# A change to a kernel

A Trainium2 kernel in raw Bass. Each change is traced through the code before it is run; then its result is given, and at the end why.

## The inputs

From the reference program:

~~~python
D_MODEL = 1024
BATCH = 1
SEQ = 512
DEPTH = 1
GRID_W = 64
CTX_LEN = 256
D_MIX = D_MODEL
EPS = 1e-6
ML_W = D_MIX // 2
ML_HEADS = 4
ML_DH = ML_W // ML_HEADS
ML_CHUNK = 64
CONV_W = 3
ML_COLS = 4 * ML_W + 4 * ML_HEADS
RW_W = D_MIX - ML_W
RW_DH = 64
RW_HEADS = RW_W // RW_DH
RW_LORA_W = 64
RW_LORA_A = 64
RW_LORA_G = 160
RW_LN_EPS = 64e-5
RW_COLS = 3 * RW_W + 2 * RW_LORA_W + 2 * RW_LORA_A + RW_LORA_G
RW_SPLITS = (RW_W, 2 * RW_W, 3 * RW_W, 3 * RW_W + 2 * RW_LORA_W, 3 * RW_W + 2 * RW_LORA_W + 2 * RW_LORA_A)
P_IN = ML_COLS + RW_COLS
N_EXPERTS = 16
EC_FACTOR = 2
D_EXPERT = 2816
kernel_name = "hybrid_mlstm_rwkv7_ecmoe_dit"
F32 = jnp.float32
_drawn_inputs = setup_inputs
def setup_inputs(seed: int = 0) -> dict:
    key = jax.random.key(seed)
    ks = iter(jax.random.split(key, 40))
    nrm = lambda shape, s: jax.random.normal(next(ks), shape, F32) * s
    L = DEPTH
    f_bias = jnp.linspace(3.0, 6.0, ML_HEADS, dtype=F32)
    zb = jnp.zeros((ML_HEADS,), F32)
    gate_base = jnp.concatenate([zb, f_bias, zb, f_bias])
    return {
        "x": nrm((BATCH, SEQ, D_MODEL), 1.0),
        "c": nrm((BATCH, D_MODEL), 1.0),
        "ctx": nrm((BATCH, CTX_LEN, D_MODEL), 1.0),
        "c_ctx": nrm((D_MODEL,), 1.0),
        "mod_w": nrm((L, D_MODEL, 6 * D_MODEL), 0.5 * D_MODEL ** -0.5),
        "mod_b": nrm((L, 6 * D_MODEL), 0.02),
        "norm1_g": 1.0 + nrm((L, D_MODEL), 0.05),
        "w_in": nrm((L, D_MODEL, P_IN), D_MODEL ** -0.5),
        "ml_conv_w": nrm((L, CONV_W, 2 * ML_W), CONV_W ** -0.5),
        "ml_conv_b": nrm((L, 2 * ML_W), 0.02),
        "ml_gate_b": gate_base + nrm((L, 4 * ML_HEADS), 0.1),
        "ml_norm_g": 1.0 + nrm((L, ML_W), 0.05),
        "rw_mu": jax.random.uniform(next(ks), (L, 2, RW_COLS), F32, 0.05, 0.45),
        "rw_w0": jnp.linspace(-6.0, 1.0, RW_W, dtype=F32) + nrm((L, 2, RW_W), 0.1),
        "rw_w_up": nrm((L, 2, RW_LORA_W, RW_W), 0.1 * RW_LORA_W ** -0.5),
        "rw_a0": nrm((L, 2, RW_W), 0.1),
        "rw_a_up": nrm((L, 2, RW_LORA_A, RW_W), 0.1 * RW_LORA_A ** -0.5),
        "rw_g_up": nrm((L, RW_LORA_G, RW_W), RW_LORA_G ** -0.5),
        "rw_k_k": 0.85 + nrm((L, RW_W), 0.05),
        "rw_k_a": 1.0 + nrm((L, RW_W), 0.05),
        "rw_r_k": nrm((L, RW_HEADS, RW_DH), 0.1),
        "rw_ln_g": 1.0 + nrm((L, RW_W), 0.05),
        "rw_ln_b": nrm((L, RW_W), 0.02),
        "w_out": nrm((L, D_MIX, D_MODEL), D_MIX ** -0.5),
        "norm2_g": 1.0 + nrm((L, D_MODEL), 0.05),
        "router_w": nrm((L, D_MODEL, N_EXPERTS), D_MODEL ** -0.5),
        "exp_w1": nrm((L, N_EXPERTS, D_MODEL, D_EXPERT), D_MODEL ** -0.5),
        "exp_w3": nrm((L, N_EXPERTS, D_MODEL, D_EXPERT), D_MODEL ** -0.5),
        "exp_w2": nrm((L, N_EXPERTS, D_EXPERT, D_MODEL), D_EXPERT ** -0.5),
        "final_g": 1.0 + nrm((D_MODEL,), 0.05),
    }
def setup_inputs(seed=0):
    import zlib
    import numpy as np
    out = dict(_drawn_inputs(seed))
    spreads = {}
    factors = {'mod_b': 3.11,
     'norm1_g': 4.067,
     'ml_conv_b': 64.0,
     'ml_norm_g': 7.904,
     'rw_w_up': 8.0,
     'rw_a0': 8.0,
     'rw_a_up': 8.0,
     'rw_k_k': 14.944,
     'rw_k_a': 4.091,
     'rw_ln_g': 7.755,
     'rw_ln_b': 64.0,
     'norm2_g': 5.322}
    for name, (base, spread) in spreads.items():
        noise = np.random.default_rng([zlib.crc32(name.encode()), seed]).standard_normal(out[name].shape)
        drawn = base * np.exp(spread * noise) if base else spread * noise
        out[name] = __import__('jax').numpy.asarray(drawn.astype(out[name].dtype))
    for name, factor in factors.items():
        out[name] = (out[name] * factor).astype(out[name].dtype)
    return out
~~~

## The kernel

This version passes the check below. Parts that the changes do not touch are left out, as marked.

~~~python
from contextlib import ExitStack
import concourse.bass as bass
from concourse import mybir
F32 = mybir.dt.float32
ALU = mybir.AluOpType
ACT = mybir.ActivationFunctionType
X = mybir.AxisListType.X
P = 128
D = 1024
KD = D // P
TL, TC = 512, 256
TT = TL + TC
NL, NC = TL // P, TC // P
GW = 64
GR = TL // GW
EPS = 1e-6
# ... lines 17 to 28 left out
VECS = {}
def _plan_vectors():
    for tile, names in enumerate((
        (("c", 8), ("c_ctx", 8), ("mod_b", 48), ("norm1_g", 8), ("norm2_g", 8), ("final_g", 8),
# ... lines 33 to 35 left out
    )):
        at = 0
        for name, n in names:
            VECS[name] = (tile, at, n)
            at += n
        assert at <= P
_plan_vectors()
class Space:
    def __init__(self, nc, ctx):
        self.nc, self.ctx, self.sems = nc, ctx, []
        ctx.callback(self.clear_sems)
    def sb(self, name, shape, dt=F32):
        return self.ctx.enter_context(self.nc.sbuf_tensor(name, shape, dt))
    def ps(self, name, shape, dt=F32):
        return self.ctx.enter_context(self.nc.psum_tensor(name, shape, dt))
# ... lines 51 to 67 left out
def front(nc, t, keep, ms, Q):
    with ExitStack() as ctx:
        m = Space(nc, ctx)
        SLOTS = 3
        ring = m.sb("w_ring", [P, SLOTS, KD * 512])
        vrow = m.sb("vec_rows", [P, 2, P])
        xt = m.sb("x_tokens", [P, NL + NC, D])
# ... lines 75 to 77 left out
        ss = m.sb("row_squares", [P, NL + NC])
        rt = m.sb("row_root", [P, NL + NC])
        rs = m.sb("row_rstd", [P, NL + NC])
        modl = m.sb("mod_latent", [P, 48])
        modc = m.sb("mod_context", [P, 16])
        s1 = m.sb("scale1", [P, 2, KD])
        bsrc = m.sb("bcast_source", [P, 44])
# ... lines 85 to 91 left out
        ps = m.ps("front_psum", [P, 8, 512])
        vec_in, x_in, gate_in, gbias_in = m.sem("vec_in"), m.sem("x_in"), m.sem("gate_in"), m.sem("gbias_in")
        ring_in = [m.sem(f"ring_in{i}") for i in range(SLOTS)]
        ring_used = m.sem("ring_used")
        vec_zero, ident_ok, vec_T, cols_ok = m.sem("vec_zero"), m.sem("ident_ok"), m.sem("vec_T"), m.sem("cols_ok")
        silu_ok, s1_ok, bsrc_ok, bT = m.sem("silu_ok"), m.sem("s1_ok"), m.sem("bsrc_ok"), m.sem("bT")
        sq_ok, root_ok, xs_ok = m.sem("sq_ok"), m.sem("root_ok"), m.sem("xs_ok")
        rstd_ok = m.sem("rstd_ok")
        xT_mm, xnl_ok, xnc_ok = m.sem("xT_mm"), m.sem("xnl_ok"), m.sem("xnc_ok")
        proj_mm, proj_out, staged = m.sem("proj_mm"), m.sem("proj_out"), m.sem("staged")
        wg_ok, dch, gch, fin, acc_done = m.sem("wg_ok"), m.sem("dve_chain"), m.sem("pool_chain"), m.sem("front_out"), m.sem("acc_done")
        act_chain = m.sem("act_chain")
        col = keep["col"]
        def cv(name, j=0, n=1):
            tile, at, _ = VECS[name]
            return col[:, tile, at + j:at + j + n]
# ... lines 108 to 125 stand in the diff
                last_of[task[2]] = i
        def has_ctx(kind, j):
            return kind in ("gate", "k") or (kind == "rw" and 4 <= j < 14)
        def two_banks(i):
            return 2 * (i % 3), 2 * (i % 3) + 1
        block = ctx.enter_context(nc.Block())
        @block.sync
        def _(sp):
            sp.wait_ge(vec_zero, 1)
            nvec = 0
            for name, (tile, at, n) in VECS.items():
                if name in ("mu_prev", "mu_next"):
                    j = 0 if name == "mu_prev" else 1
                    mu = t["rw_mu"][0, j]
                    sp.dma_start(vrow[at:at + 15, tile, :], mu[0:1920].rearrange("(r p) -> r p", p=P)).then_inc(vec_in, 16)
                    sp.dma_start(vrow[at + 15:at + 16, tile, 0:32], mu[1920:1952].rearrange("(r p) -> r p", r=1)).then_inc(vec_in, 16)
                    nvec += 2
                    continue
                src = {"c": lambda: t["c"][0], "c_ctx": lambda: t["c_ctx"], "final_g": lambda: t["final_g"]}.get(name, lambda: t[name][0])()
                if len(src.shape) == 2:
                    src = src.rearrange("a b -> (a b)")
# ... lines 147 to 165 stand in the diff
            link = Chain(g, gch)
            ident = keep["ident"]
# ... lines 168 to 183 stand in the diff
        @block.tensor
        def _(pe):
            ident = keep["ident"]
            pe.wait_ge(ident_ok, 1)
            pe.wait_ge(vec_in, 16 * NVEC)
            for i in range(2):
# ... lines 190 to 202 stand in the diff
                    pe.wait_ge(xnl_ok, k - 2)
                    pe.wait_ge(xnc_ok, k - 2)
                b0, b1 = two_banks(k)
                for i in range(NL + NC):
# ... lines 207 to 217 stand in the diff
                if kind == "gate":
                    pe.wait_ge(wg_ok, 2 + j)
                else:
                    pe.wait_ge(ring_in[n % SLOTS], 16 * (n // SLOTS + 1))
                if kind in "vo":
                    for k in range(KD):
                        lhs = xnl[:, k, j * P:(j + 1) * P] if j < NL else xnc[:, k, (j - NL) * P:(j - NL + 1) * P]
                        last = pe.matmul(ps[:, b0, :], lhs, slot(n)[:, k, :], start=(k == 0), stop=(k == KD - 1))
                else:
                    wsrc = wg if kind == "gate" else slot(n)
                    for k in range(KD):
                        last = pe.matmul(ps[0:w, b0, :], wsrc[:, k, c0:c0 + w], xnl[:, k, :], start=(k == 0), stop=(k == KD - 1))
                    if has_ctx(kind, j):
# ... lines 231 to 236 stand in the diff
            a.activation(csil[:, 0, :], cv("c", 0, 8), ACT.Silu)
            a.activation(csil[:, 1, :], cv("c_ctx", 0, 8), ACT.Silu).then_inc(silu_ok, 1)
            for i in range(NL + NC):
                a.wait_ge(x_in, 16 * (NL + NC))
# ... lines 241 to 246 stand in the diff
            for k in range(KD):
                a.wait_ge(xT_mm, k + 1)
                b0, b1 = two_banks(k)
                a.activation(xnc[:, k, :], ps[:, b1, 0:TC], ACT.Identity, scale=s1[:, 1, k:k + 1],
                             bias=modc[:, k:k + 1]).then_inc(xnc_ok, 1)
            nst, nac = 0, 0
            link = Chain(a, act_chain)
            for i, (kind, j, n, c0, w) in enumerate(tasks):
                b0, b1 = two_banks(i)
                if kind == "gate":
                    a.wait_ge(gbias_in, 16 * 4)
                    a.wait_ge(proj_mm, i + 1)
# ... lines 259 to 261 left out
                elif kind in "qk":
# ... lines 263 to 266 left out
                    a.wait_ge(proj_mm, i + 1)
                    s_ = nst % 3
                    last = a.activation(acc[:, s_, TC:TT], ps[:, b0, :], ACT.Identity, scale=cv("ml_conv_w", 8 + o), bias=cv("ml_conv_b", o))
                    if kind == "k":
                        last = a.activation(acc[:, s_, 0:TC], ps[:, b1, 0:TC], ACT.Identity, scale=cv("ml_conv_w", 8 + o), bias=cv("ml_conv_b", o))
# ... lines 272 to 277 left out
                elif kind == "v":
                    a.wait_ge(proj_mm, i + 1)
                    it = j + NC if j < NL else j - NL
                    a.copy(keep["mv"][:, it, :, 0:MLD], bank(ps, b0).rearrange("p (h d) -> p h d", h=MLH)).then_inc(proj_out, 1)
                elif kind == "o":
                    a.wait_ge(proj_mm, i + 1)
                    a.activation(keep["mo"][:, j, :], bank(ps, b0), ACT.Sigmoid).then_inc(proj_out, 1)
                else:
# ... lines 286 to 288 left out
                    a.wait_ge(proj_mm, i + 1)
# ... lines 290 to 293 left out
                        last = a.copy(zst[0:w, s_, 0:TC], ps[0:w, b1, 0:TC])
                    last.then_inc(proj_out, 1)
        @block.vector
        def _(v):
            link = Chain(v, dch)
            v.wait_ge(vec_T, 1)
            link(nc.vector.tensor_copy(col[:].rearrange("p a b -> p (a b)"), ps[:, 7, 0:2 * P]))
            nc.vector.tensor_copy(bsrc[:, 40:44], cv("ml_norm_g", 0, 4)).then_inc(cols_ok, 1)
            v.wait_ge(root_ok, 1)
            link(nc.vector.reciprocal(rs[:], rt[:]))
            for i in range(NL + NC):
# ... lines 305 to 328 stand in the diff
                if kind in "qk":
                    nst += 1
                    v.wait_ge(staged, nst)
                    o = 4 * (kind == "k") + j
                    segs = [(TC, bank(ps, b0), TL)] + ([(0, ps[:, b1, 0:TC], TC)] if kind == "k" else [])
                    for s0, src, n_ in segs:
                        A = acc[:, nst % 3, s0:s0 + n_]
                        link(nc.vector.scalar_tensor_tensor(A[:, 1:n_], src[:, 0:n_ - 1], cv("ml_conv_w", o), A[:, 1:n_], ALU.mult, ALU.add))
                        last = nc.vector.scalar_tensor_tensor(A[:, 0:n_ - 1], src[:, 1:n_], cv("ml_conv_w", 16 + o), A[:, 0:n_ - 1], ALU.mult, ALU.add)
                    last.then_inc(acc_done, 1)
                elif kind == "rw":
                    nac += 1
                    v.wait_ge(proj_out, i + 1)
                    dst = keep["rw"][0:w, j, :] if j < 14 else keep["rg"][0:w, j - 14, :]
                    z = zst[0:w, nac % 3, :]
                    segs = [(TC, TL, TC if j < 14 else 0)] + ([(0, TC, 0)] if has_ctx(kind, j) else [])
                    for s0, n_, d0 in segs:
                        A, Z = dst[:, d0:d0 + n_], z[:, s0:s0 + n_]
                        link(nc.vector.tensor_scalar(A, Z, shc[0:w, j:j + 1], None, ALU.mult))
                        link(nc.vector.scalar_tensor_tensor(A[:, 1:n_], Z[:, 0:n_ - 1], cv("mu_prev", j)[0:w], A[:, 1:n_], ALU.mult, ALU.add))
# ... lines 349 to 354 stand in the diff
        rows = keep["gate_rows"]
        R = 36
        tmp = m.sb("gate_tmp", [R, TT])
        ones = m.sb("gate_ones", [R, TT])
        lf = m.sb("log_f", [R, TT])
        B = m.sb("cum_log_f", [R, TT])
        A = m.sb("log_weight", [R, TT])
        M = m.sb("running_max", [R, TT])
        nM = m.sb("neg_max", [R, TL])
        mt = m.sb("stabiliser", [R, TL])
        sel = m.sb("row_select", [R, 2 * MLH, P])
        acol = m.sb("log_weight_col", [P, NC + NL, R])
        ecol = m.sb("exp_neg_stab", [P, NL, R])
        nms = m.sb("neg_max_bcast", [P, 2, 2, TL])
        W = m.sb("weights", [P, 2, 2, NC + NL, TL])
# ... lines 370 to 386 left out
        ident = keep["ident"]
        def span(d, kt):
            if kt < NC:
                return 0, TL
            j = kt - NC
            return (j * P, TL) if d == 0 else (0, (j + 1) * P)
        def reach(d, tt):
            return [kt for kt in range(NC + NL) if kt < NC or (kt - NC <= tt if d == 0 else kt - NC >= tt)]
        NK = NC + NL
        block = ctx.enter_context(nc.Block())
        @block.gpsimd
        def _(g):
# ... lines 399 to 405 left out
            for h in range(MLH):
                for kt in range(NK):
                    for d in range(2):
                        if kt < NC:
                            continue
                        g.wait_ge(e_ok, 2 * (NK * h + kt) + d + 1)
                        w = W[:, h % 2, d, kt, (kt - NC) * P:(kt - NC + 1) * P]
                        nc.gpsimd.tensor_tensor(w, w, tri[:, d, :], ALU.mult).then_inc(mask_ok, 1)
        @block.tensor
        def _(pe):
            pe.wait_ge(rows_ok, 1)
            for kt in range(NK):
                last = pe.transpose(hp[:, 0, kt * R:(kt + 1) * R], A[:, kt * P:(kt + 1) * P], ident[0:R, 0:R])
            for tt in range(NL):
                last = pe.transpose(hp[:, 1, tt * R:(tt + 1) * R], mt[:, tt * P:(tt + 1) * P], ident[0:R, 0:R])
# ... lines 421 to 426 left out
            def scores(h):
                for kt in range(NK):
# ... lines 429 to 431 left out
                    pe.matmul(st[:, n % 2, :], keep["mk"][:, h, kt * P:(kt + 1) * P] if kt < NC else
                              keep["mk"][:, h, TC + (kt - NC) * P:TC + (kt - NC + 1) * P],
# ... lines 434 to 456 left out
            for h in range(MLH):
                pe.wait_ge(norm_ok, 1)
                for tt in range(NL):
                    last = pe.transpose(hp[:, h, tt * P:(tt + 1) * P], hs[:, tt, h, :], ident[:])
                last.then_inc(out_mm, 1)
        @block.scalar
        def _(a):
# ... lines 464 to 469 left out
            for h in range(MLH):
# ... lines 471 to 475 left out
                for kt in range(NK):
                    for d in range(2):
                        a.wait_ge(d_ok, 2 * (NK * h + kt) + d + 1)
                        c0, c1 = span(d, kt)
                        w = W[:, h % 2, d, kt, c0:c1]
                        a.activation(w, w, ACT.Exp).then_inc(e_ok, 1)
            a.wait_ge(hss_ok, 1)
            a.activation(hrt[:], hss[:], ACT.Sqrt, scale=1.0 / MLD, bias=keep["eps"][:, 0:1]).then_inc(hroot_ok, 1)
        @block.vector
        def _(v):
# ... lines 486 to 489 left out
            for u in range(2 * MLH):
                r = 32 * (u // MLH) + u % MLH
                nc.vector.tensor_copy(sel[:, u, :], ident[0:R, r:r + 1].to_broadcast([R, P]))
# ... lines 493 to 497 left out
            link(nc.vector.tensor_tensor_scan(B[F_, :], ones[F_, :], lf[F_, :], 0.0, ALU.mult, ALU.add))
            link(nc.vector.tensor_tensor_scan(B[BW, TC - 1::-1], ones[BW, 0:TC], lf[BW, TC - 1::-1], 0.0, ALU.mult, ALU.add))
            link(nc.vector.tensor_tensor_scan(B[BW, TT - 1:TC - 1:-1], ones[BW, TC:TT], lf[BW, TT - 1:TC - 1:-1], B[BW, 0:1], ALU.mult, ALU.add))
# ... lines 501 to 505 left out
            nc.vector.tensor_tensor(mt[:], B[:, TC:TT], M[:, TC:TT], ALU.add).then_inc(rows_ok, 1)
            v.wait_ge(cols_mm, 1)
            link(nc.vector.tensor_copy(acol[:].rearrange("p a b -> p (a b)"), hp[:, 0, 0:NK * R]))
            v.sem_inc(acols_ok, 1)
            def exponents(h):
                for kt in range(NK):
                    for d in range(2):
                        v.wait_ge(nb_ok, 2 * h + d + 1)
                        c0, c1 = span(d, kt)
                        r = 32 * d + h
                        nc.vector.tensor_scalar(W[:, h % 2, d, kt, c0:c1], nms[:, h % 2, d, c0:c1], acol[:, kt, r:r + 1], 0.0,
                                                ALU.add, ALU.min).then_inc(d_ok, 1)
            def weights(h):
                for kt in range(NK):
                    n = NK * h + kt
                    v.wait_ge(st_mm, n + 1)
                    for d in range(2):
                        if kt < NC:
                            v.wait_ge(e_ok, 2 * n + d + 1)
                        else:
                            v.wait_ge(mask_ok, 2 * (NL * h + kt - NC) + d + 1)
                        c0, c1 = span(d, kt)
                        w = W[:, h % 2, d, kt, c0:c1]
                        nc.vector.scalar_tensor_tensor(w, st[:, n % 2, c0:c1], MLD ** -0.5, w, ALU.mult, ALU.mult).then_inc(w_ok, 1)
            def heads_out(h):
                v.wait_ge(pv_mm, h + 1)
                for d in range(2):
# ... lines 533 to 539 left out
                    for tt in range(NL):
# ... lines 541 to 544 left out
                        else:
                            last = nc.vector.scalar_tensor_tensor(hs[:, tt, h, :], num, sc, hs[:, tt, h, :], ALU.mult, ALU.add)
# ... lines 547 to 560 left out
            nc.vector.tensor_reduce(hss[:], sq[:], X, ALU.add).then_inc(hss_ok, 1)
# ... lines 562 to 566 left out
            _, at, _ = VECS["ml_norm_g"]
            for h in range(MLH):
                v.wait_ge(out_mm, h + 1)
                nc.vector.tensor_scalar(keep["mq"][:, h, :], hp[:, h, :], keep["col"][:, 0, at + h:at + h + 1], None, ALU.mult)
def rwkv(nc, t, keep):
    with ExitStack() as ctx:
        m = Space(nc, ctx)
        rw, rg, col = keep["rw"], keep["rg"], keep["col"]
# ... lines 575 to 600 left out
        PT, S, DG = Xi, C0, C1
# ... lines 602 to 607 left out
        ps = m.ps("rwkv_psum", [P, 8, 512])
# ... lines 609 to 613 left out
        ident = keep["ident"]
# ... lines 615 to 641 left out
        place = {x: n for n, x in enumerate(seq)}
        takers = {"VT": "a", "G": "v", "KT": "a", "AV": "a", "BT": "a", "XT": "a", "P": "a", "XN": "v", "ZN": "v",
                  "M3": "a", "M4": "v", "M5": "a", "S": "v"}
        def at(stage, i):
            return ps[:, place[(stage, i)] % NB, :]
        block = ctx.enter_context(nc.Block())
        @block.sync
        def _(sp):
            sp.dma_start(wup[:], t["rw_w_up"][0].rearrange("j r c -> (j r) c")).then_inc(lw_in, 16)
            sp.dma_start(aup[:], t["rw_a_up"][0].rearrange("j r c -> (j r) c")).then_inc(lw_in, 16)
            sp.dma_start(gup[:, 0, :], t["rw_g_up"][0, 0:P, :]).then_inc(lw_in, 16)
            sp.dma_start(gup[0:32, 1, :], t["rw_g_up"][0, P:160, :]).then_inc(lw_in, 16)
        @block.gpsimd
        def _(g):
# ... lines 656 to 665 left out
            for h in range(2):
# ... lines 667 to 680 left out
                link(ps_.tensor_copy(i2[hs_, :], ident[hs_, hs_]))
# ... lines 682 to 684 left out
            with g.Fori(0, PAIRS) as it:
# ... lines 686 to 692 left out
                ps_.tensor_copy(one(vs[:]), rw[:, bass.ds(it + 8, 1), :]).then_inc(sem("pair_in"), 1)
                for l in range(LV):
                    for gi, (d, q) in enumerate(groups):
# ... lines 696 to 701 left out
                        elif l >= 2:
# ... lines 703 to 714 left out
        def _(pe):
            pe.wait_ge(cst, 1)
            pe.wait_ge(tanh_ok, 1)
            with pe.Fori(0, PAIRS) as it:
                def W(name, n, cnt):
                    pe.wait_ge(sem(name), it * n + cnt)
                    pe.sem_inc(sem("passed"), 1)
# ... lines 722 to 734 left out
                for d in range(2):
                    if d == 1:
                        W("lora_out", 2, 1)
                    for j, wsl in enumerate((wus, aus)):
                        for b_, (c0, c1) in enumerate(((0, 512), (512, TT))):
                            last = pe.matmul(ps[:, 2 * j + b_, 0:c1 - c0], wsl[half(d), :], rw[half(d), 12 + j, c0:c1], start=True, stop=True)
# ... lines 741 to 745 left out
                for i in range(3):
                    claim("VT", i)
                    for c in range(4):
                        last = pe.transpose(at("VT", i)[0:L, c * P:(c + 1) * P], vs[:, (4 * i + c) * L:(4 * i + c + 1) * L], ident[:])
                    done(last, "mm_VT")
                for d in range(2):
                    W("prep", 2, d + 1)
                    for i in range(6):
# ... lines 754 to 756 left out
                        for c in range(4):
                            cc = 4 * q + c
                            last = pe.matmul(at("G", 6 * d + i)[:, c * P:c * P + w * L], BK[d][half(h), cc, :, :],
                                             KR[d][half(h), cc, 0:w, :], start=True, stop=True)
                        done(last, "mm_G")
                    for i in range(3):
                        claim("KT", 3 * d + i)
                        for c in range(4):
                            last = pe.transpose(at("KT", 3 * d + i)[0:L, c * P:(c + 1) * P], KR[d][:, 4 * i + c, 0, :], ident[:])
                        done(last, "mm_KT")
                for gi, (d, q) in enumerate(groups):
# ... lines 768 to 770 left out
                    for c in range(4):
                        for h in range(2):
                            last = pe.matmul(at("AV", gi)[half(h), c * L:(c + 1) * L], GB[d][h][half(1 - h), 4 * q + c, 0, :],
                                             SV[d][h][half(1 - h), 4 * q + c, :], start=True, stop=True)
                    done(last, "mm_AV")
                for gi, (d, q) in enumerate(groups):
                    claim("BT", gi)
                    W("bk_scaled", 2, d + 1)
                    for c in range(4):
                        last = pe.transpose(at("BT", gi)[:, c * P:(c + 1) * P], BK[d][:, 4 * q + c, :, :].rearrange("p s l -> p (s l)"), ident[:])
                    done(last, "mm_BT")
                def mm6(stage, i, d, q, lhs, rhs, n=1):
                    claim(stage, i)
                    for c in range(4):
                        for h in range(2):
                            o = at(stage, i)[half(h), c * n * L:(c + 1) * n * L]
                            last = pe.matmul(o, lhs[d][half(h), 4 * q + c, :], rhs(h, 4 * q + c), start=True, stop=True)
                    done(last, "mm_" + stage)
                for gi, (d, q) in enumerate(groups):
                    W("Z1", NG, gi + 1)
                    mm6("XT", gi, d, q, Z, lambda h, c: i2[half(h), :])
                for l in range(1, LV):
                    C = (C0, C1)[l % 2]
                    for gi, (d, q) in enumerate(groups):
# ... lines 795 to 800 left out
                    for gi, (d, q) in enumerate(groups):
# ... lines 802 to 807 left out
                for gi, (d, q) in enumerate(groups):
# ... lines 809 to 812 left out
                for gi, (d, q) in enumerate(groups):
# ... lines 814 to 817 left out
                    for c in range(4):
                        for h in range(2):
                            cc = 4 * q + c
                            last = pe.matmul(at("M4", gi)[half(h), (2 * c + w0 - 1) * L:(2 * c + 2) * L], RU[d][half(h), cc, 0, :],
# ... lines 822 to 824 left out
                    for c in range(4):
                        for h in range(2):
                            cc = 4 * q + c
                            last = pe.matmul(at("M5", gi)[half(h), c * L:(c + 1) * L], GB[d][h][:, cc, 2, :],
                                             SV[d][h][:, cc, :], start=True, stop=True)
                    done(last, "mm_M5")
                for s_ in range(CH - 1):
# ... lines 832 to 837 left out
                    for d in range(2):
                        c = order[d][s_]
                        for h in range(2):
                            last = pe.matmul(at("S", s_)[half(h), d * L:(d + 1) * L], PT[d][half(h), c, :], S[d][half(h), c, :], start=True, stop=True)
# ... lines 842 to 858 left out
        def _(a):
            a.wait_ge(cst, 1)
            a.activation(rw[:, 12, :], rw[:, 12, :], ACT.Tanh)
            a.activation(rg[:, 0, :], rg[:, 0, :], ACT.Sigmoid)
            a.activation(rg[0:32, 1, :], rg[0:32, 1, :], ACT.Sigmoid).then_inc(tanh_ok, 1)
            with a.Fori(0, PAIRS) as it:
# ... lines 865 to 871 left out
                for d in range(2):
# ... lines 873 to 875 left out
                    for j, T in enumerate((T0, T1)):
                        for b_, (c0, c1) in enumerate(((0, 512), (512, TT))):
                            last = a.activation(T[d][:, c0:c1], ps[:, 2 * j + b_, 0:c1 - c0], ACT.Sigmoid, bias=sc[:, 2 * j + d:2 * j + d + 1])
                    done(last, "lora_out")
                for d in range(2):
# ... lines 881 to 893 left out
                    if d == 0:
                        for i in range(3):
                            W("mm_VT", 3, i + 1)
                            src = at("VT", i).rearrange("p (c n) -> p c n", n=P)
                            for dd in range(2):
                                a.copy(SV[dd][0][64:P, 4 * i:4 * i + 4, :], src[0:L, :, 0:L])
                                last = a.copy(SV[dd][1][0:64, 4 * i:4 * i + 4, :], src[0:L, :, L:P])
                            done(last, "a_VT")
                for i in range(6):
                    W("mm_KT", 6, i + 1)
                    d, q = i // 3, i % 3
                    src = at("KT", i).rearrange("p (c n) -> p c n", n=P)
                    a.mul(RU[d][0:64, cs(q), 0, :], src[0:L, :, 0:L], -1.0)
                    done(a.mul(RU[d][64:P, cs(q), 0, :], src[0:L, :, L:P], -1.0), "a_KT")
                for i, (d, q) in enumerate(groups):
                    W("mm_AV", NG, i + 1)
                    done(a.mul(RU[d][:, cs(q), 1, :], at("AV", i)[:, 0:4 * L].rearrange("p (c l) -> p c l", l=L), -1.0), "a_AV")
                for i, (d, q) in enumerate(groups):
                    W("mm_BT", NG, i + 1)
                    src = at("BT", i).rearrange("p (c n) -> p c n", n=P)
# ... lines 914 to 925 left out
                for i, (d, q) in enumerate(groups):
                    W("mm_M3", NG, i + 1)
                    src = at("M3", i).rearrange("p (c n) -> p c n", n=P)
# ... lines 929 to 941 left out
        def _(v):
# ... lines 943 to 958 left out
            v.sem_inc(pcs, 1)
            v.sem_inc(sem("pass_done"), 1)
            with v.Fori(0, PAIRS) as it:
# ... lines 962 to 977 left out
                for d in range(2):
# ... lines 979 to 1005 left out
                    v.sem_inc(sem("prep_used"), 1)
                for d in range(2):
                    for i in range(6):
# ... lines 1009 to 1011 left out
                        src = at("G", 6 * d + i).rearrange("p (c s l) -> p c s l", c=4, s=2)
# ... lines 1013 to 1032 left out
                for i, (d, q) in enumerate(groups):
                    W("mm_M4", NG, i + 1)
                    src = at("M4", i).rearrange("p (c n) -> p c n", n=P)
# ... lines 1036 to 1047 left out
                        last = vv.tensor_tensor(S[d][:, n_, :], at("S", s_)[:, d * L:(d + 1) * L], RU[d][:, c, 1, :], ALU.add)
# ... lines 1049 to 1062 left out
def experts(nc, t, out, keep):
    with ExitStack() as ctx:
        m = Space(nc, ctx)
        SLOTS, OUTW = 6, 2
# ... lines 1067 to 1096 left out
        ps = m.ps("moe_psum", [P, 8, 512])
# ... lines 1098 to 1103 left out
        ident = keep["ident"]
        AHEAD = {"pe": ("gather_mm", "slot_mm", "hidT_mm", "scatter_mm"), "act": ("silu_ok", "hidT_ok", "ys_ok"), "dve": ("hid_ok", "acc_ok")}
        one_more = set(sum(AHEAD.values(), ()))
        ring_in = [m.sem(f"expert_in{i}") for i in range(SLOTS)]
        wo_in, x_in, rt_in, slot_free, out_s = sem("wo_in"), sem("x_in"), sem("router_in"), sem("slot_free"), sem("stored")
        def slot(n):
            return ring[:, (n + OUTW) % SLOTS, :]
# ... lines 1111 to 1119 left out
        index = {x: n for n, x in enumerate(loads)}
# ... lines 1121 to 1123 left out
        def _(sp):
            for i in range(OUTW):
                sp.dma_start(ring[:, i, :].rearrange("p (k n) -> p k n", k=KD), wo_v[:, :, i * 512:(i + 1) * 512]).then_inc(wo_in, 16)
            sp.dma_start(h1[:], t["x"][0].rearrange("(t p) d -> p t d", p=P)).then_inc(x_in, 16)
            sp.dma_start(rwt[:], t["router_w"][0].rearrange("(k p) e -> p k e", p=P)).then_inc(rt_in, 16)
            with sp.Fori(0, NE // 2) as it:
                for n, (kind, s_) in enumerate(loads):
                    e, j = s_ // FCH, s_ % FCH
                    w = width(j)
                    sp.wait_ge(slot_free, it * LOADS + n + 1)
                    if kind == "w2":
                        src = t["exp_w2"][0, bass.ds(it * 2 + e, 1), j * 512:j * 512 + w, :].rearrange("a (f p) n -> p (a f) n", p=P)
                        dst = slot(n)[:, 0:(w // P) * D].rearrange("p (f n) -> p f n", n=D)
                    else:
                        src = t["exp_" + kind][0, bass.ds(it * 2 + e, 1), :, j * 512:j * 512 + w].rearrange("a (k p) n -> p (a k) n", p=P)
                        dst = slot(n)[:, 0:KD * w].rearrange("p (k n) -> p k n", k=KD)
                    sp.dma_start(dst, src).then_inc(ring_in[(n + OUTW) % SLOTS], 16)
            sp.wait_ge(sem("out_ok"), NL)
            sp.dma_start(out[0].rearrange("(t p) d -> p t d", p=P), h1[:]).then_inc(out_s, 16)
            sp.wait_ge(out_s, 16)
# ... lines 1144 to 1153 left out
        def _(pe):
            pe.sem_inc(slot_free, SLOTS - OUTW)
# ... lines 1156 to 1163 left out
            for tt in range(NL):
                for hf in range(2):
                    for f in range(8):
                        src = (keep["mq"], keep["mo"])[f // 4]
# ... lines 1168 to 1190 left out
            for name in AHEAD["pe"]:
                pe.sem_inc(sem(name), 1)
            with pe.Fori(0, NE // 2) as it:
# ... lines 1194 to 1207 left out
                def up(s_):
# ... lines 1209 to 1213 left out
                    for n in (n1, n3):
                        pe.wait_ge(ring_in[(n + OUTW) % SLOTS], (it * (LOADS // SLOTS) + n // SLOTS + 1) * 16)
# ... lines 1216 to 1222 left out
                def turn(s_):
# ... lines 1224 to 1226 left out
                    pe.sem_inc(sem("passed"), 1)
# ... lines 1228 to 1230 left out
                def down(s_):
# ... lines 1232 to 1236 left out
                    pe.wait_ge(ring_in[(n + OUTW) % SLOTS], (it * (LOADS // SLOTS) + n // SLOTS + 1) * 16)
# ... lines 1238 to 1264 left out
        def _(a):
# ... lines 1266 to 1271 left out
            a.activation(small[:, 1, :], small[:, 0, :], ACT.Sqrt, scale=1.0 / D, bias=keep["eps"][:, 0:1]).then_inc(sem("root"), 1)
# ... lines 1273 to 1279 left out
            for name in AHEAD["act"]:
                a.sem_inc(sem(name), 1)
            with a.Fori(0, NE // 2) as it:
# ... lines 1283 to 1290 left out
                def silu(s_):
                    w = width(s_ % FCH)
                    pe_done = index[("w3", s_)] + 1
                    a.wait_ge(slot_free, it * LOADS + SLOTS + pe_done)
# ... lines 1295 to 1299 left out
                def turned(s_):
# ... lines 1301 to 1303 left out
                    if s_ >= FCH:
                        a.wait_ge(slot_free, it * LOADS + SLOTS + index[("w2", s_ - FCH)] + 1)
                    a.copy(hidT[:, 4 * j:4 * j + n, :], ps[:, TB, 0:n * CAP].rearrange("p (f n) -> p f n", n=CAP)).then_inc(sem("hidT_ok"), 1)
                def expert_out(e):
                    a.wait_ge(slot_free, it * LOADS + SLOTS + index[("w2", FCH * e + FCH - 1)] + 1)
# ... lines 1309 to 1325 left out
            a.activation(small[:, 6, :], small[:, 5, :], ACT.Sqrt, scale=1.0 / D, bias=keep["eps"][:, 0:1]).then_inc(sem("root"), 1)
        @block.vector
        def _(v):
# ... lines 1329 to 1343 left out
            v.wait_ge(x_in, 16)
            for tt in range(NL):
                for hf in range(2):
# ... lines 1347 to 1349 left out
                    vv.tensor_tensor(h1[:, tt, c], h1[:, tt, c], h2[:, tt, c], ALU.add).then_inc(sem("h1_ok"), 1)
            v.sem_inc(slot_free, OUTW)
            v.wait_ge(sem("root"), 1)
            link(vv.reciprocal(small[:, 2, :], small[:, 1, :]))
            for tt in range(NL):
                link(vv.scalar_tensor_tensor(h2[:, tt, :], h1[:, tt, :], small[:, 2, tt:tt + 1], bc[:, 1, :], ALU.mult, ALU.mult))
                vv.tensor_tensor(h2[:, tt, :], h2[:, tt, :], bc[:, 2, :], ALU.add).then_inc(sem("h2_ok"), 1)
# ... lines 1357 to 1363 left out
            for r in range(CAP // 8):
                src = affT if r == 0 else work
# ... lines 1366 to 1370 left out
            vv.tensor_scalar(pos[:], pos[:], -1.0, None, ALU.add).then_inc(sem("pos_ok"), 1)
# ... lines 1372 to 1379 left out
            for name in AHEAD["dve"]:
                v.sem_inc(sem(name), 1)
            with v.Fori(0, NE // 2) as it:
# ... lines 1383 to 1397 left out
                for i in range(8):
                    W("scatter_mm", 8, i + 1)
                    y = yacc[i % 2][:, i // 2, :]
                    vv.tensor_tensor(y, y, ps[:, MB[i % 3], :], ALU.add).then_inc(sem("acc_ok"), 1)
# ... lines 1402 to 1422 left out
        keep = {
            "ident": m.sb("ident", [P, P]),
            "eps": m.sb("eps", [P, 1]),
            "col": m.sb("columns", [P, 2, P]),
            "brow": m.sb("bcast_rows", [44, P]),
            "mq": m.sb("mlstm_q_then_out", [P, 4, TL]),
# ... lines 1429 to 1432 left out
            keep["rw"] = mm.sb("rwkv_in", [P, 14, TT])
# ... lines 1434 to 1460 left out
~~~

## The check

Each version is built for the chip and then run in the instruction-level simulator with its race detector on. The run must end, and the outputs must be finite and agree with the reference within bounds. A version can fail by a data race, a semaphore race, a deadlock, NaN or inf, wrong values, a read of memory that it has not written, or a refusal by the build. The simulator fills memory that was never written with NaN and refuses most reads of bytes that still belong to an earlier tile.

## Change 1, to the kernel above

~~~diff
--- before.py
+++ after.py
@@ -108,18 +108,25 @@
         mod_v = t["mod_w"][0].rearrange("(k p) n -> p k n", p=P)
         win_v = t["w_in"][0].rearrange("(k p) n -> p k n", p=P)
         RW0 = 4 * MLW + 4 * MLH
-        stream = [(mod_v, 512 * n, 512) for n in range(12)]
-        stream += [(win_v, 512 * n, 512) for n in range(4)]
-        stream += [(win_v, RW0 + 512 * n, 512) for n in range(3)] + [(win_v, RW0 + 1536, 416)]
+        MOD1, MODS, WIN = 4, 12, 8
+        win = [(win_v, 512 * n, 512) for n in range(4)]
+        win += [(win_v, RW0 + 512 * n, 512) for n in range(3)] + [(win_v, RW0 + 1536, 416)]
+        stream = [(mod_v, 512 * n, 512) for n in range(MOD1)]
+        for n in range(WIN):
+            stream += [win[n], (mod_v, 512 * (MOD1 + n), 512)]
+        def mod_at(n):
+            return n if n < MOD1 else MOD1 + 2 * (n - MOD1) + 1
+        def win_at(n):
+            return MOD1 + 2 * n
         def slot(n):
             return ring[:, n % SLOTS, :].rearrange("p (k n) -> p k n", k=KD)
         tasks = [("gate", 0, None, 0, 36), ("gate", 1, None, 0, 36)]
-        tasks += [("q", j, 12, 128 * j, P) for j in range(4)]
-        tasks += [("k", j, 13, 128 * j, P) for j in range(4)]
-        tasks += [("v", j, 14, 0, 512) for j in range(NL + NC)]
-        tasks += [("o", j, 15, 0, 512) for j in range(NL)]
-        tasks += [("rw", j, 16 + j // 4, 128 * (j % 4), P) for j in range(14)]
-        tasks += [("rw", 14, 19, 256, P), ("rw", 15, 19, 384, 32)]
+        tasks += [("q", j, win_at(0), 128 * j, P) for j in range(4)]
+        tasks += [("k", j, win_at(1), 128 * j, P) for j in range(4)]
+        tasks += [("v", j, win_at(2), 0, 512) for j in range(NL + NC)]
+        tasks += [("o", j, win_at(3), 0, 512) for j in range(NL)]
+        tasks += [("rw", j, win_at(4 + j // 4), 128 * (j % 4), P) for j in range(14)]
+        tasks += [("rw", 14, win_at(7), 256, P), ("rw", 15, win_at(7), 384, 32)]
         last_of = {}
         for i, task in enumerate(tasks):
             if task[2] is not None:
@@ -147,19 +154,24 @@
                 sp.dma_start(vrow[at:at + n, tile, :], src.rearrange("(r p) -> r p", p=P)).then_inc(vec_in, 16)
                 nvec += 1
             assert nvec == NVEC
+            def load(n):
+                src, c0, w = stream[n]
+                old = n - SLOTS
+                if old in last_of:
+                    sp.wait_ge(proj_mm, last_of[old] + 1)
+                elif old >= 0:
+                    sp.wait_ge(ring_used, [mod_at(c) for c in range(MODS)].index(old) + 1)
+                sp.dma_start(slot(n)[:, :, 0:w], src[:, :, c0:c0 + w]).then_inc(ring_in[n % SLOTS], 16)
+            for n in range(SLOTS):
+                load(n)
             sp.dma_start(wgi[:, :, :], win_v[:, :, 4 * MLW:RW0]).then_inc(gate_in, 16)
             sp.wait_ge(wg_ok, 1)
             gbv = t["ml_gate_b"][0].rearrange("(d g h o) -> d g h o", d=2, g=2, o=1)
             for d_ in range(2):
                 for g_ in range(2):
                     sp.dma_start(gb[32 * d_:32 * d_ + 4, g_:g_ + 1], gbv[d_, g_]).then_inc(gbias_in, 16)
-            for n, (src, c0, w) in enumerate(stream):
-                old = n - SLOTS
-                if 0 <= old < 12:
-                    sp.wait_ge(ring_used, old + 1)
-                elif old >= 12:
-                    sp.wait_ge(proj_mm, last_of[old] + 1)
-                sp.dma_start(slot(n)[:, :, 0:w], src[:, :, c0:c0 + w]).then_inc(ring_in[n % SLOTS], 16)
+            for n in range(SLOTS, len(stream)):
+                load(n)
         @block.gpsimd
         def _(g):
             nc.gpsimd.memset(vrow[:], 0.0).then_inc(vec_zero, 1)
@@ -168,16 +180,16 @@
             link(nc.gpsimd.memset(ident[:], 0.0))
             nc.gpsimd.affine_select(out=ident[:], in_=ident[:], compare_op=ALU.not_equal, fill=1.0, base=0,
                                     pattern=[[-1, P]], channel_multiplier=1).then_inc(ident_ok, 1)
+            nc.gpsimd.memset(keep["eps"][:], EPS)
             nc.gpsimd.memset(gb[:], 0.0).then_inc(wg_ok, 1)
+            for i in range(NL + NC):
+                src = t["x"][0, i * P:(i + 1) * P, :] if i < NL else t["ctx"][0, (i - NL) * P:(i - NL + 1) * P, :]
+                g.dma_start(xt[:, i, :], src).then_inc(x_in, 16)
             nc.gpsimd.memset(keep["mv"][:, :, :, MLD:MLD + 1], 1.0)
-            nc.gpsimd.memset(keep["eps"][:], EPS)
             link(nc.gpsimd.memset(wg[:], 0.0))
             g.wait_ge(gate_in, 16)
             nc.gpsimd.tensor_copy(wg[:, :, 0:4], wgi[:, :, 0:4])
             nc.gpsimd.tensor_copy(wg[:, :, 32:36], wgi[:, :, 8:12]).then_inc(wg_ok, 1)
-            for i in range(NL + NC):
-                src = t["x"][0, i * P:(i + 1) * P, :] if i < NL else t["ctx"][0, (i - NL) * P:(i - NL + 1) * P, :]
-                g.dma_start(xt[:, i, :], src).then_inc(x_in, 16)
             g.wait_ge(proj_mm, 1)
             nc.gpsimd.tensor_copy(wg[:, :, 0:4], wgi[:, :, 4:8])
             nc.gpsimd.tensor_copy(wg[:, :, 32:36], wgi[:, :, 12:16]).then_inc(wg_ok, 1)
@@ -190,13 +202,17 @@
                 last = pe.transpose(ps[:, 7, i * P:(i + 1) * P], vrow[:, i, :], ident[:])
             last.then_inc(vec_T, 1)
             pe.wait_ge(silu_ok, 1)
-            for n in range(12):
+            def modulation(c):
+                n = mod_at(c)
+                b, at = (6, 4 * c) if c < MOD1 else (7, 4 * (c - MOD1))
                 pe.wait_ge(ring_in[n % SLOTS], 16 * (n // SLOTS + 1))
                 for j in range(4):
                     for k in range(KD):
-                        last = pe.matmul(ps[:, 6, 2 * (4 * n + j):2 * (4 * n + j) + 2], slot(n)[:, k, j * P:(j + 1) * P],
+                        last = pe.matmul(ps[:, b, 2 * (at + j):2 * (at + j) + 2], slot(n)[:, k, j * P:(j + 1) * P],
                                          csil[:, :, k], start=(k == 0), stop=(k == KD - 1))
                 last.then_inc(ring_used, 1)
+            for c in range(MOD1):
+                modulation(c)
             for k in range(KD):
                 pe.wait_ge(xs_ok, NL + NC)
                 if k >= 3:
@@ -207,11 +223,13 @@
                     dst = ps[:, b0, i * P:(i + 1) * P] if i < NL else ps[:, b1, (i - NL) * P:(i - NL + 1) * P]
                     last = pe.transpose(dst, xt[:, i, k * P:(k + 1) * P], ident[:])
                 last.then_inc(xT_mm, 1)
-            pe.wait_ge(bsrc_ok, 1)
-            pe.transpose(ps[0:44, 7, 0:P], bsrc[:, :], ident[:]).then_inc(bT, 1)
             pe.wait_ge(xnl_ok, KD)
             pe.wait_ge(xnc_ok, KD)
+            late = MOD1
             for i, (kind, j, n, c0, w) in enumerate(tasks):
+                if n is not None and i == last_of[n]:
+                    modulation(late)
+                    late += 1
                 if i >= 3:
                     pe.wait_ge(proj_out, i - 2)
                 b0, b1 = two_banks(i)
@@ -231,6 +249,8 @@
                         for k in range(KD):
                             last = pe.matmul(ps[0:w, b1, 0:TC], wsrc[:, k, c0:c0 + w], xnc[:, k, :], start=(k == 0), stop=(k == KD - 1))
                 last.then_inc(proj_mm, 1)
+            pe.wait_ge(bsrc_ok, 1)
+            pe.transpose(ps[0:44, 6, 0:P], bsrc[:, :], ident[:]).then_inc(bT, 1)
         @block.scalar
         def _(a):
             a.wait_ge(cols_ok, 1)
@@ -241,6 +261,7 @@
                 if i >= 1:
                     a.wait_ge(sq_ok, i)
                 a.activation(junk, xt[:, i, :], ACT.Square, accum_out=ss[:, i:i + 1]).then_inc(sq_ok, 1)
+            a.wait_ge(wg_ok, 1)
             a.wait_ge(sq_ok, NL + NC)
             a.activation(rt[:], ss[:], ACT.Sqrt, scale=1.0 / D, bias=keep["eps"][:, 0:1]).then_inc(root_ok, 1)
             a.wait_ge(s1_ok, 1)
@@ -305,24 +326,18 @@
                 nc.vector.tensor_scalar(xt[:, i, :], xt[:, i, :], rs[:, i:i + 1], None, ALU.mult).then_inc(xs_ok, 1)
             link(nc.vector.tensor_tensor(shc[:], cv("mu_prev", 0, 16), cv("mu_next", 0, 16), ALU.add))
             link(nc.vector.tensor_scalar(shc[:], shc[:], -1.0, 1.0, ALU.mult, ALU.add))
-            v.wait_ge(ring_used, 12)
-            modp = ps[:, 6, 0:96].rearrange("p (j s) -> p j s", s=2)
-            link(nc.vector.tensor_tensor(modl[:], modp[:, :, 0], cv("mod_b", 0, 48), ALU.add))
-            link(nc.vector.tensor_tensor(modc[:], modp[:, 0:16, 1], cv("mod_b", 0, 16), ALU.add))
+            v.wait_ge(ring_used, MOD1)
+            modp = ps[:, 6, 0:8 * MOD1].rearrange("p (j s) -> p j s", s=2)
+            link(nc.vector.tensor_tensor(modl[:, 0:16], modp[:, :, 0], cv("mod_b", 0, 16), ALU.add))
+            link(nc.vector.tensor_tensor(modc[:], modp[:, :, 1], cv("mod_b", 0, 16), ALU.add))
             link(nc.vector.scalar_tensor_tensor(s1[:, 0, :], modl[:, 8:16], 1.0, cv("norm1_g", 0, 8), ALU.add, ALU.mult))
             link(nc.vector.scalar_tensor_tensor(s1[:, 1, :], modc[:, 8:16], 1.0, cv("norm1_g", 0, 8), ALU.add, ALU.mult))
-            nc.vector.tensor_copy(bsrc[:, 0:8], modl[:, 16:24]).then_inc(s1_ok, 1)
-            nc.vector.scalar_tensor_tensor(bsrc[:, 8:16], modl[:, 32:40], 1.0, cv("norm2_g", 0, 8), ALU.add, ALU.mult)
-            nc.vector.tensor_copy(bsrc[:, 16:24], modl[:, 24:32])
-            nc.vector.tensor_copy(bsrc[:, 24:32], modl[:, 40:48])
-            nc.vector.tensor_copy(bsrc[:, 32:40], cv("final_g", 0, 8)).then_inc(bsrc_ok, 1)
+            v.sem_inc(s1_ok, 1)
             for k in range(KD):
                 v.wait_ge(xT_mm, k + 1)
                 b0, b1 = two_banks(k)
                 nc.vector.tensor_scalar(xnl[:, k, :], bank(ps, b0), s1[:, 0, k:k + 1], modl[:, k:k + 1],
                                         ALU.mult, ALU.add).then_inc(xnl_ok, 1)
-            v.wait_ge(bT, 1)
-            nc.vector.tensor_copy(keep["brow"][:], ps[0:44, 7, 0:P])
             nst, nac = 0, 0
             for i, (kind, j, n, c0, w) in enumerate(tasks):
                 b0, b1 = two_banks(i)
@@ -349,6 +364,16 @@
                         last = nc.vector.scalar_tensor_tensor(A[:, 0:n_ - 1], Z[:, 1:n_], cv("mu_next", j)[0:w], A[:, 0:n_ - 1], ALU.mult, ALU.add)
                     last.then_inc(fin, 1)
                     v.wait_ge(fin, nac)
+            v.wait_ge(ring_used, MODS)
+            modp = ps[:, 7, 0:8 * (MODS - MOD1)].rearrange("p (j s) -> p j s", s=2)
+            link(nc.vector.tensor_tensor(modl[:, 16:48], modp[:, :, 0], cv("mod_b", 16, 32), ALU.add))
+            nc.vector.tensor_copy(bsrc[:, 0:8], modl[:, 16:24])
+            nc.vector.scalar_tensor_tensor(bsrc[:, 8:16], modl[:, 32:40], 1.0, cv("norm2_g", 0, 8), ALU.add, ALU.mult)
+            nc.vector.tensor_copy(bsrc[:, 16:24], modl[:, 24:32])
+            nc.vector.tensor_copy(bsrc[:, 24:32], modl[:, 40:48])
+            nc.vector.tensor_copy(bsrc[:, 32:40], cv("final_g", 0, 8)).then_inc(bsrc_ok, 1)
+            v.wait_ge(bT, 1)
+            nc.vector.tensor_copy(keep["brow"][:], ps[0:44, 6, 0:P])
 def mlstm(nc, t, keep):
     with ExitStack() as ctx:
         m = Space(nc, ctx)
~~~

### Trace

1. Hunks in order.
- Stream plan: `stream` now holds modulation chunks 0–3, then `win[n]` and a modulation chunk alternately. `mod_at` and `win_at` give indices, and the task tuples use `win_at`.
- SP: the loads become `load(n)`. Loads 0–2 go before `wgi`, the rest after the `gb` DMAs. Touches ring, `ring_in`, `ring_used`, `proj_mm`.
- Pool: the `eps` memset and the six x/ctx DMAs move forward. Touches `wg_ok`, `x_in`, `xt`.
- PE: `modulation(c)` writes bank 6 for c<4 and bank 7 otherwise. Late chunks are placed before the last task of each window.
- PE: the `bsrc` transpose moves to the end, into bank 6.
- ACT: a new `a.wait_ge(wg_ok, 1)`.
- DVE: `modl[:, 0:16]`, `modc` and `s1` stay early. `modl[:, 16:48]`, `bsrc` and `brow` move to the end. `s1_ok` becomes a `v.sem_inc`.

2. Index plan. The stream is mod 0,1,2,3 at 0–3, then win0 at 4, mod4 at 5, win1 at 6, mod5 at 7, up to win7 at 18 and mod11 at 19. `mod_at(4)` = 4+0+1 = 5 and `mod_at(11)` = 4+14+1 = 19. `win_at(7)` = 18. Length is 4+16 = 20, as before. Tasks: gate 0,1; q 2–5 (n=4); k 6–9 (6); v 10–15 (8); o 16–19 (10); rw j 0–3 at 20–23 (12), 24–27 (14), 28–31 (16), and j 12–15 at 32–35 (18). The 416-wide window 7 is used up to 384+32 = 416. `last_of` = {4:5, 6:9, 8:15, 10:19, 12:23, 14:27, 16:31, 18:35}.

3. Could a reload overwrite a live slot?
- load(3): old 0, not in `last_of`, index 0, so `ring_used` ≥ 1. load(4) needs 2, load(5) needs 3, load(6) (old 3) needs 4.
- load(7): old 4 is in `last_of`, so `proj_mm` ≥ 6, meaning task 5, the last reader of stream 4.
- load(8): old 5 has index 4, so `ring_used` ≥ 5. The fifth increment is `modulation(4)`, which reads stream 5.
- Middle, load(13): old 10 needs `proj_mm` ≥ 20, task 19.
- load(18): old 15 = `mod_at(9)`, needs `ring_used` ≥ 10. load(19): old 16 needs `proj_mm` ≥ 32.

Every wait names the last reader of its slot. The increments sit on matmuls, and the Trainium skill (TensorE page) says matmuls complete in program order.

4. Do the in-order SP loads and the PE order form a cycle? PE runs `modulation(4)` before task 5 and needs stream 5. That load waits only for `ring_used` 3, and load 4 before it only for 2. `modulation(5)` before task 9 needs stream 7, which needs `proj_mm` 6, already produced. Tasks 10–15 need stream 8, behind load 7 and `ring_used` 5, both earlier. `modulation(6)` before task 15 needs stream 9, with `proj_mm` 10 from task 9. Last: tasks 32–35 need stream 18. That is behind load 17 (old 14, `proj_mm` 28) and `ring_used` 10, which `modulation(9)` gives before task 27. `modulation(11)` before task 35 needs stream 19, `proj_mm` 32 from task 31. Each need points to a strictly earlier PE instruction, so there is no cycle. `late` runs 4 to 11 over eight windows.

5. Can `ring_in` be met by the wrong DMA? Stream 5 waits slot 2 at 16*(5//3+1) = 32, made by loads 2 and 5. Load 8, the next on that semaphore, is issued only after `modulation(4)`, itself after the wait for 32. Stream 19 waits slot 1 at 112, after loads 1,4,7,10,13,16,19, seven in all. At most one DMA per slot semaphore is in flight, the condition the DMA page sets.

6. SP start-up. Loads 0–2 have negative `old`, so no wait. `wgi` follows, then `wg_ok` ≥ 1, which Pool raises on the `gb` memset before it waits on anything but its chain. Pool's `gate_in` 16 comes from `wgi`, already issued. PE's first gate task needs `wg_ok` 2, made after that. Pool then needs `proj_mm` 1 for the second gate weights. That chain ends.

7. Is `eps` written before `Sqrt` reads it? The old path ran through the x DMAs issued after the chained `wg` memset; those DMAs now leave earlier. The new wait is `a.wait_ge(wg_ok, 1)`, whose first increment is the `gb` memset, directly after the `eps` memset. The GPSIMD page says each core takes instructions in order and an instruction completes only when all eight cores signal with writes landed. Each core finished its `eps` share before its `gb` share, so `gb` completion covers `eps`. Later increments of `wg_ok` come from Pool too, so value 1 has a single maker.

8. The x DMAs write `xt`, whose first readers wait `x_in` 96 = 16*6, the full total of all six. The move drops the old incidental wait on `gate_in`; `xt` has no earlier writer in the printed lines. The definition of `junk` is left out, and nothing printed makes the move touch it.

9. Bank 6 early. `modulation(0..3)` fills columns 0–31: chunk 3, j 3 gives 2*15 = 30,31. DVE waits `ring_used` 4 and views 0:32 as 16 pairs; `modl[:, 0:16]` and `modc` are 16 wide. PE cannot write bank 6 meanwhile: next come transposes in banks 0–5, then tasks in 0–5, and late chunks in bank 7.

10. Bank 7 late. The vector transposes left columns 0–255 there and DVE copied them under `link` before `cols_ok`. ACT's silu waits on that, and PE waits `silu_ok` before any modulation. So the copy precedes the first late write. Late chunks fill 2*(4*(c-4)+j): 0 to 63. Each pair's `start=True` clears bits of the whole bank (PSUM page), but every pair's eight-step group finishes before the next begins, and data is kept. Task groups interleave only between calls and use other banks. DVE views 64 columns as 32 pairs after `ring_used` 12 and reads the first of each pair. PE may then run task 35, in banks 4 and 5, so there is no bank conflict.

11. Values: pair p of bank 7 is modulation chunk 16+p, matched by `modl[:, 16:48]` and `cv("mod_b", 16, 32)`. The slices 16:24, 24:32, 32:40 and 40:48 feed `bsrc` as before. `csil` has no printed writer after silu.

12. Does `v.sem_inc(s1_ok, 1)` fire before `s1` lands? A sequencer increment is no completion signal by itself. `Chain` is left out, but `link(...)` receives an instruction already issued. The printed read-after-write sequence `modl` to `s1` therefore needs its wait behind the instruction. `modl`, `modc` and both `s1` writes are each passed to `link`, so the increment follows their completion. ACT reads exactly these.

13. Tail. DVE ends its task loop, waits `ring_used` 12, writes `modl` under `link`, fills `bsrc`, and the last copy raises `bsrc_ok`; the VectorE queue is strict FIFO. PE waits `bsrc_ok` after task 35, none of whose work depends on it. It transposes [128,44] into `ps[0:44, 6, 0:P]`, and raises `bT`. DVE's old bank 6 reads were linked long before `bsrc_ok`. DVE then copies to `brow`, both 44 by 128. `bsrc[:, 40:44]` was written ahead of `cols_ok`. No engine waits on `brow` inside this block. The final copy carries no increment and its readers are in later phases past the Block's end; how that exit drains is not printed.

14. Python scope: `modulation` has its own `n`, `b`, `at`, `last`; `late` belongs to the PE function itself. `n is not None` guards the gate tasks. No buffer or semaphore was added.

15. Forecast: no fault follows from the printed lines. The riskiest new access is the late modulation write to bank 7 with its ring slot shared with the projections. In bank 7 it is closed by PE's `silu_ok` wait on one side and DVE's `v.wait_ge(ring_used, MODS)` on the other. The `eps` read, closed by `a.wait_ge(wg_ok, 1)`, is second. Residual doubt rests on hidden aliases and the block exit. A pass is expected.

Verdict before the run: it passes the check (chance of passing: 91 in 100).

### Result

The version passed the check.

## Why change 1 passed

A near version failed with a data race:

~~~text
RaceCondition: Single-core race (core 0)
READ(eps) without proper synchronization with prior op WRITE(eps) which is Pool instruction #17, but this READ is only synchronized with Pool instructions through #8.
Prior Instruction I-132 :  PL Memset out=[dt.float32@eps_set:[[1, 128], [1, 1]]] mode=Const constant=897988541 
Current Instruction I-1122 : ACT Activation wait:S[sq_ok]>=6 out=[dt.float32@row_root_set:[[6, 128], [1, 6]]] in=[dt.float32@row_squares_set:[[6, 128], [1, 6]], dt.float32@eps_set:[[1, 128], [1, 1]], 0.0009765625, 0] func=ActivationFunctionType.Sqrt  update:S[root_ok]++1
~~~

From that version to this one:

~~~diff
--- before.py
+++ after.py
@@ -181,4 +181,5 @@
             nc.gpsimd.affine_select(out=ident[:], in_=ident[:], compare_op=ALU.not_equal, fill=1.0, base=0,
                                     pattern=[[-1, P]], channel_multiplier=1).then_inc(ident_ok, 1)
+            nc.gpsimd.memset(keep["eps"][:], EPS)
             nc.gpsimd.memset(gb[:], 0.0).then_inc(wg_ok, 1)
             for i in range(NL + NC):
@@ -186,5 +187,4 @@
                 g.dma_start(xt[:, i, :], src).then_inc(x_in, 16)
             nc.gpsimd.memset(keep["mv"][:, :, :, MLD:MLD + 1], 1.0)
-            nc.gpsimd.memset(keep["eps"][:], EPS)
             link(nc.gpsimd.memset(wg[:], 0.0))
             g.wait_ge(gate_in, 16)
@@ -262,4 +262,5 @@
                     a.wait_ge(sq_ok, i)
                 a.activation(junk, xt[:, i, :], ACT.Square, accum_out=ss[:, i:i + 1]).then_inc(sq_ok, 1)
+            a.wait_ge(wg_ok, 1)
             a.wait_ge(sq_ok, NL + NC)
             a.activation(rt[:], ss[:], ACT.Sqrt, scale=1.0 / D, bias=keep["eps"][:, 0:1]).then_inc(root_ok, 1)
~~~

The easiest place to break was the `eps` operand of ACT's first `Sqrt`. In the earlier kernel the `eps` memset stood before `link(nc.gpsimd.memset(wg[:], 0.0))` and before the six x/ctx DMAs, so ACT's `a.wait_ge(x_in, 16 * (NL + NC))` likely carried the order (`Chain` is left out). Change 1 moves those DMAs earlier, so `x_in` can no longer vouch for a memset behind them.

The near version had just that. The memset stood after the DMAs and ACT had no other wait on Pool. Its message names the pair: the Pool `Memset` of `eps` is Pool instruction #17, while ACT's `Sqrt` is synchronized only through #8.

This version writes `eps` directly before `nc.gpsimd.memset(gb[:], 0.0).then_inc(wg_ok, 1)` and adds `a.wait_ge(wg_ok, 1)` ahead of the `Sqrt`. That increment is the first on `wg_ok`. The GPSIMD page has each core take instructions in order and an instruction complete only when all eight cores have signalled, so its completion covers the `eps` write.

The rule comes from the message: a read on another engine must be synchronized through the producing instruction, here by a wait. The ring holds because `load(n)` waits for the last reader of stream `n - SLOTS`.

On a chip. No chip run of this version is shown, and a pass in the simulator leaves that open.

The trace in hindsight. The forecast was right. Step 7 decided it: it saw the old cover leave with the x DMAs and closed the read with the new `wg_ok` wait. Step 15 ranks this second behind bank 7, yet it is where the near version failed.

Step 10 is false in "PE may then run task 35, in banks 4 and 5". DVE reads the late columns of bank 7 only after its task loop, whose last wait on another engine is `proj_out` 36, so task 35 is already done. Task 35 also writes only bank 4, since `has_ctx("rw", 15)` is false. Step 12 is loose in "ACT reads exactly these": ACT's printed reads are `s1[:, 1, k:k + 1]` and `modc`, while `modl` and `s1[:, 0, :]` are read by DVE; the conclusion stands.

The ring, bank and index counts in steps 2 to 5, 9 and 11 recount correctly. Steps 7 (shape of `gb`), 8 (`junk`), 12 (`Chain`) and 13 (block exit) rested on left-out lines; the pass settles them for the checker only.

To carry over. When DMAs are moved ahead of other work on their issuing queue, list every write that their completion semaphore used to cover for another engine, and find for each such read a wait that proves the write complete, such as one on an increment attached to that write or to a later compute instruction of the same engine.
